# A change to a kernel

A Trainium2 kernel in Tile. Each change is traced through the code before it is run; then its result is given, and at the end why.

## The inputs

From the reference program:

~~~python
D_MODEL = 1024
BATCH = 1
SEQ = 1024
DEPTH = 1
CHUNK = 64
Q_BLOCK = 128
HEAD_DIM = 64
FOX_HEADS = 8
SB_HEADS = 8
FOX_WIDTH = FOX_HEADS * HEAD_DIM
SB_WIDTH = SB_HEADS * HEAD_DIM
MIX_WIDTH = FOX_WIDTH + SB_WIDTH
IN_SPLITS = (FOX_WIDTH, FOX_WIDTH, FOX_WIDTH, FOX_WIDTH, FOX_HEADS,
             SB_WIDTH, SB_WIDTH, SB_WIDTH, SB_WIDTH)
IN_WIDTH = 4 * FOX_WIDTH + FOX_HEADS + 4 * SB_WIDTH
DEEPNORM_ALPHA = (2.0 * DEPTH) ** 0.25
DEEPNORM_BETA = (8.0 * DEPTH) ** -0.25
LN_EPS = 1e-5
kernel_name = "hybrid_fox_stickbreaking_deepnorm_adaln"
_drawn_inputs = setup_inputs
def setup_inputs(seed: int = 0) -> dict:
    key = jax.random.key(seed)
    ks = jax.random.split(key, 16)
    x = jax.random.normal(ks[0], (BATCH, SEQ, D_MODEL), jnp.float32)
    c = jax.random.normal(ks[1], (BATCH, D_MODEL), jnp.float32)
    w_ada = jax.random.normal(ks[2], (DEPTH, D_MODEL, 3 * D_MODEL), jnp.float32) * (0.5 * D_MODEL ** -0.5)
    b_ada = 0.02 * jax.random.normal(ks[3], (DEPTH, 3 * D_MODEL), jnp.float32)
    col_scale = []
    for idx, w in enumerate(IN_SPLITS):
        is_value = idx in (2, 6)
        col_scale.append(jnp.full((w,), DEEPNORM_BETA if is_value else 1.0, jnp.float32))
    col_scale = jnp.concatenate(col_scale)
    w_in = jax.random.normal(ks[4], (DEPTH, D_MODEL, IN_WIDTH), jnp.float32) * (D_MODEL ** -0.5) * col_scale
    b_f = 2.0 + 0.5 * jax.random.normal(ks[5], (DEPTH, FOX_HEADS), jnp.float32)
    w_out = jax.random.normal(ks[6], (DEPTH, MIX_WIDTH, D_MODEL), jnp.float32) * (MIX_WIDTH ** -0.5) * DEEPNORM_BETA
    ln_g = 1.0 + 0.02 * jax.random.normal(ks[7], (DEPTH, D_MODEL), jnp.float32)
    ln_b = 0.02 * jax.random.normal(ks[8], (DEPTH, D_MODEL), jnp.float32)
    return {"x": x, "c": c, "w_ada": w_ada, "b_ada": b_ada, "w_in": w_in, "b_f": b_f,
            "w_out": w_out, "ln_g": ln_g, "ln_b": ln_b}
def setup_inputs(seed=0):
    import zlib
    import numpy as np
    out = dict(_drawn_inputs(seed))
    spreads = {}
    factors = {'b_ada': 8.0, 'b_f': 64.0, 'ln_g': 8.19, 'ln_b': 8.56}
    for name, (base, spread) in spreads.items():
        noise = np.random.default_rng([zlib.crc32(name.encode()), seed]).standard_normal(out[name].shape)
        drawn = base * np.exp(spread * noise) if base else spread * noise
        out[name] = __import__('jax').numpy.asarray(drawn.astype(out[name].dtype))
    for name, factor in factors.items():
        out[name] = (out[name] * factor).astype(out[name].dtype)
    return out
~~~

## The kernel

This version passes the check below.

~~~python
from contextlib import ExitStack
import concourse.bass as bass
import concourse.tile as tile
from concourse import mybir
from concourse.masks import make_identity
from concourse._compat import with_exitstack
F32 = mybir.dt.float32
F32R = mybir.dt.float32r
AF = mybir.ActivationFunctionType
ALU = mybir.AluOpType
P = 128
SEQ = 1024
D = 1024
NB = 8
NPAIR = 8
HD = 64
EPS = 1e-5
ALPHA = 2.0 ** 0.25
SCALE = HD ** -0.5
MASKED = -1.0e30
BIG = 3.0e38
@with_exitstack
def tile_hybrid_layer(
    ctx: ExitStack,
    tc: tile.TileContext,
    x: bass.AP,
    c_t: bass.AP,
    b_ss: bass.AP,
    b_gate: bass.AP,
    w_ss: bass.AP,
    w_gate: bass.AP,
    w_qkg: bass.AP,
    w_vf: bass.AP,
    w_v: bass.AP,
    b_f: bass.AP,
    w_out: bass.AP,
    ln_g: bass.AP,
    ln_b: bass.AP,
    out: bass.AP,
):
    nc = tc.nc
    cp = ctx.enter_context(tc.tile_pool(name="const", bufs=1))
    sb = ctx.enter_context(tc.tile_pool(name="sb", bufs=1))
    ps = ctx.enter_context(tc.tile_pool(name="ps", bufs=1, space=bass.MemoryType.PSUM))
    dr = ctx.enter_context(tc.tile_pool(name="dr", bufs=1, space=bass.MemoryType.DRAM))
    def big(tag, bufs, name, dt=F32, shape=None):
        return sb.tile(shape or [P, 1024], dt, tag=tag, bufs=bufs, name=name)
    def att_tile(name, dt=F32):
        return big("att", 6, name, dt)
    def pt_tile(name, dt=F32R, shape=None):
        return big("pt", 3, name, dt, shape or [P, 2, 1024])
    def acc_tile(name):
        return ps.tile([P, 512], F32, tag="acc", bufs=2, name=name)
    def pv_tile(name, which=0):
        return ps.tile([P, 512], F32, tag=f"pv{which}", bufs=1, name=name)
    def t_tile(name):
        return ps.tile([P, 512], F32, tag="T", bufs=2, name=name)
    def s_tile(name):
        return ps.tile([P, 2, 512], F32, tag="S", bufs=1, name=name)
    RING = 5
    WARM = (4, 1, 1, 0, 0)
    NORM_ON = {6: nc.vector, 7: nc.vector}
    FLOG = 4
    FROW = 8
    GATE = 10
    SPACE = 5
    BEHIND = 1
    def after(*instructions):
        stack = ExitStack()
        for i in instructions:
            stack.enter_context(tc.issue_after(i.ins))
        return stack
    ident = cp.tile([P, P], F32, tag="ident", name="ident")
    make_identity(nc, ident)
    causal = cp.tile([P, P], F32, tag="causal", name="causal")
    nc.gpsimd.memset(causal, 0.0)
    nc.gpsimd.affine_select(out=causal, in_=causal, pattern=[[-1, P]], base=0,
                            channel_multiplier=1, compare_op=ALU.is_ge, fill=MASKED)
    ones = cp.tile([P, 1], F32, tag="ones", name="ones")
    nc.gpsimd.memset(ones, 1.0)
    half = cp.tile([P, 1], F32R, tag="half", name="half")
    nc.gpsimd.memset(half.bitcast(F32), 0.5)
    qz = [[cp.tile([P, P], F32R, tag=f"qz{h}{b}", name=f"qz{h}{b}") for b in range(2)] for h in range(2)]
    for h in range(2):
        for t in qz[h]:
            nc.gpsimd.memset(t.bitcast(F32), 0.0)
    gate = cp.tile([P, D], F32, tag="gate", name="gate")
    mhalf = cp.tile([P, 1], F32, tag="mhalf", name="mhalf")
    nc.gpsimd.memset(mhalf, -0.5)
    y_dr = dr.tile([NPAIR, P, SEQ], F32, tag="y_dr", name="y_dr")
    wo_dr = dr.tile([2, NPAIR, P, D], F32, tag="wo_dr", name="wo_dr")
    f_dr = dr.tile([8, SEQ], F32, tag="f_dr", name="f_dr")
    def raw_tile(name):
        return sb.tile([P, 528], F32, tag="wraw", bufs=2, name=name)
    def ring_w(key):
        return [sb.tile([P, 528], F32R, tag=tag, bufs=RING, name=f"{tag}_{key}") for tag in ("whi", "wlo")]
    def fetch_w(key, src, n, scale=None, home=None):
        raw = raw_tile(f"raw_{key}")[:, :n]
        nc.sync.dma_start(raw, src)
        if scale is not None:
            nc.gpsimd.tensor_tensor(raw, raw, scale, op=ALU.mult)
        hi, lo = home or ring_w(key)
        nc.gpsimd.tensor_scalar(hi[:, :n], raw, 1.0, 1.0, op0=ALU.mult, op1=ALU.mult)
        nc.gpsimd.tensor_tensor(lo[:, :n], raw, hi.bitcast(F32)[:, :n], op=ALU.subtract)
        return hi, lo
    def fetch_half(p, m, h):
        return fetch_w(f"{p}_{m}_{h}", w_qkg[p, m, h], 512)
    def fetch_m(p, m):
        return [fetch_half(p, m, h) for h in range(2)]
    E = mybir.EngineType
    pe_order = tc.manual_schedule(engines={E.PE})
    pe_order.__enter__()
    start_order = tc.manual_schedule(engines={E.SP})
    start_order.__enter__()
    c_sb = cp.tile([P, NB], F32, tag="c_sb", name="c_sb")
    xt, wss_sb, late_x = [], [], []
    def load_x(t):
        if t == 6:
            late_x.append(pt_tile("x_67", F32))
        xi = att_tile(f"x_{t}") if t < 6 else late_x[0][:, t - 6, :]
        nc.sync.dma_start(xi, x[t * P:(t + 1) * P, :])
        xt.append(xi)
    def load_ss(kb):
        t = sb.tile([P, 2, D], F32, tag="v", bufs=3, name=f"wss_{kb}")
        for a in ((0, 1), (1, 2)) if kb < 6 else ((0, 2),):
            nc.sync.dma_start(t[:, a[0]:a[1], :], w_ss[kb, :, a[0]:a[1], :])
        wss_sb.append(t)
    bss_sb = cp.tile([P, NB, 2], F32, tag="bss", name="bss_sb")
    nc.scalar.dma_start(c_sb, c_t)
    nc.scalar.dma_start(bss_sb, b_ss)
    for t in range(2):
        load_x(t)
    nc.gpsimd.tensor_scalar_add(bss_sb[:, :, 0], bss_sb[:, :, 0], 1.0)
    cm = cp.tile([P, NB], F32, tag="cm", name="cm")
    sc = cp.tile([P, NB], F32, tag="sc", name="sc")
    nc.scalar.activation(cm, c_sb, AF.Sigmoid)
    nc.gpsimd.tensor_tensor(sc, cm, c_sb, op=ALU.mult)
    sc_all = s_tile("sc_all")
    def busy(n, acc):
        for _ in range(n):
            nc.tensor.matmul(acc.rearrange("p (a b) -> p a b", a=4), ident,
                             ident.rearrange("p (a b) -> p a b", a=1).to_broadcast([P, 4, P]),
                             start=True, stop=True)
    busy(WARM[0], sc_all[:, 0, :])
    for kt in range(NB):
        nc.tensor.matmul(sc_all[:, kt // 4, kt % 4 * P:][:, :P], sc[:, kt:kt + 1].to_broadcast([P, P]), ident,
                         start=True, stop=True)
    powed = [None]
    def ln_finish(st, name):
        mv = sb.tile([P, 2], F32, tag="mv", bufs=3, name=f"mv_{name}")
        nc.vector.bn_aggr(mv, st)
        rs = sb.tile([P, 2], F32, tag="rs", bufs=3, name=f"rs_{name}")
        nc.gpsimd.tensor_scalar_add(rs[:, 0:1], mv[:, 1:2], EPS)
        powed[0] = nc.gpsimd.tensor_tensor(rs[:, 0:1], rs[:, 0:1], mhalf, op=ALU.pow)
        return mv, rs
    def ln_stats(src, name):
        st = sb.tile([P, 3, 6], F32, tag="st", bufs=3, name=f"st_{name}")[:, :2, :]
        nc.vector.bn_stats(st[:, 0, :], src[:, 0:512])
        nc.vector.bn_stats(st[:, 1, :], src[:, 512:1024])
        return ln_finish(st, name)
    u_hi = [big(f"u{kb}", 1, f"uh_{kb}", F32R) for kb in range(NB)]
    u_lo = [big(f"v{kb}", 1, f"ul_{kb}", F32R) for kb in range(NB)]
    modc = cp.tile([P, NB, 2], F32, tag="modc", name="modc")
    norm = {}
    def norm_stats(t):
        mv, rs = norm[t] = ln_stats(xt[t], f"a{t}")
        if t not in NORM_ON:
            nc.gpsimd.tensor_scalar(rs[:, 1:2], mv[:, 0:1], rs[:, 0:1], -1.0, op0=ALU.mult, op1=ALU.mult)
    def norm_x(t, a=0, b=D):
        mv, rs = norm[t]
        xs = xt[t][:, a:b]
        if t in NORM_ON:
            return NORM_ON[t].tensor_scalar(xs, xs, mv[:, 0:1], rs[:, 0:1], op0=ALU.subtract, op1=ALU.mult)
        return nc.scalar.activation(xs, xs, AF.Identity, scale=rs[:, 0:1], bias=rs[:, 1:2])
    turn_of = []
    def in_turn(make, *args):
        with after(*turn_of):
            turn_of[:] = [make(*args)]
        return turn_of[0]
    def mod_part(kb, i):
        w = wss_sb[kb][:, i, :].rearrange("p (a b) -> p a b", a=2)
        return nc.vector.tensor_tensor_reduce(out=w, in0=sc_all, in1=w, op0=ALU.mult, op1=ALU.add, scale=1.0,
                                              scalar=bss_sb[:, kb, i:i + 1], accum_out=modc[:, kb, i:i + 1])
    def mod_terms(kb, parts=(0, 1)):
        for i in parts:
            in_turn(mod_part, kb, i)
    xT = {}
    def u_turn(kb, a=0, b=512, tp=None, tiles=None):
        tp = xT[kb, a] = tp or t_tile(f"xT_{kb}_{a}")
        for t in tiles or range(a // P, b // P):
            nc.tensor.transpose(tp[:, t * P - a:t * P - a + P], xt[t][:, kb * P:(kb + 1) * P], ident)
    def u_round(kb, a=0, b=512):
        full = xT[kb, a][:, :b - a]
        nc.scalar.activation(u_hi[kb][:, a:b], full, AF.Identity, scale=modc[:, kb, 0:1], bias=modc[:, kb, 1:2])
        return nc.scalar.activation(full, full, AF.Identity, scale=modc[:, kb, 0:1], bias=modc[:, kb, 1:2])
    def u_split(kb):
        full = raw_tile(f"u_full_{kb}")[:, :512]
        psum = xT.pop((kb, 0))[:, :512]
        s, b = (modc[:, kb, i:i + 1] for i in range(2))
        nc.scalar.activation(u_hi[kb][:, :512], psum, AF.Identity, scale=s, bias=b)
        last = nc.scalar.activation(full, psum, AF.Identity, scale=s, bias=b)
        nc.gpsimd.tensor_tensor(u_lo[kb][:, :512], full, u_hi[kb].bitcast(F32)[:, :512], op=ALU.subtract)
        return last
    def u_rest(kb, a=0, b=512):
        return nc.vector.tensor_tensor(u_lo[kb][:, a:b], xT.pop((kb, a))[:, :b - a],
                                       u_hi[kb].bitcast(F32)[:, a:b], op=ALU.subtract)
    def evac_q(p, ch, acc, qst, heads):
        s = slice(ch * 512, ch * 512 + 512)
        for h in heads:
            r = slice(h * HD, h * HD + HD)
            o = slice((1 - h) * HD, (1 - h) * HD + HD)
            nc.scalar.activation(qst[h][r, s], acc[r, :], AF.Copy, scale=SCALE)
            nc.vector.scalar_tensor_tensor(qst[h][o, s], acc[r, :], SCALE, qst[h].bitcast(F32)[r, s],
                                           op0=ALU.mult, op1=ALU.subtract)
    def evac_k(p, ch, acc, kst, klo, heads):
        s = slice(ch * 512, ch * 512 + 512)
        for h in heads:
            r = slice(h * HD, h * HD + HD)
            o = slice((1 - h) * HD, (1 - h) * HD + HD)
            first = nc.scalar.copy(kst[h][r, s], acc[r, :])
            if ch == 1 and p in (2, 4, 6):
                key_casts[:] = [first]
            kf = kst[h].bitcast(F32)
            nc.sync.dma_start(kf[o, s], kf[r, s])
            last = nc.vector.tensor_tensor(klo[r, s], acc[r, :], kf[r, s], op=ALU.subtract)
        return first, last
    def evac_g(p, ch, acc, sg):
        s = slice(ch * 512, ch * 512 + 512)
        nc.scalar.activation(sg[:, s], acc, AF.Tanh, scale=0.5)
        nc.vector.scalar_tensor_tensor(sg[:, s], sg[:, s], 1.0, acc, op0=ALU.add, op1=ALU.mult)
    def m_step(acc, tiles, kt, ch):
        hi, lo = tiles[kt // 4]
        c = slice((kt % 4) * P, (kt % 4) * P + P)
        s = slice(ch * 512, ch * 512 + 512)
        nc.tensor.matmul(acc, hi[:, c], u_hi[kt][:, s], start=(kt == 0), stop=False)
        nc.tensor.matmul(acc, hi[:, c], u_lo[kt][:, s], start=False, stop=False)
        nc.tensor.matmul(acc, lo[:, c], u_hi[kt][:, s], start=False, stop=(kt == NB - 1))
    qst, kst, klo, sgt, vt = {}, {}, {}, {}, {}
    key_casts = []
    def make_q(p):
        qst[p] = [big("q", 4, f"q_{p}_{h}", F32R) for h in range(2)]
    def make_k(p):
        kst[p] = [big("k", 4, f"k_{p}_{h}", F32R) for h in range(2)]
        klo[p] = big("kl", 2, f"kl_{p}", F32R)
    def make_g(p):
        sgt[p] = big("sg", 2, f"sg_{p}")
    def evac_m(p, m, ch, acc, heads=(0, 1)):
        if m == 0:
            evac_q(p, ch, acc, qst[p], heads)
        elif m == 1:
            return evac_k(p, ch, acc, kst[p], klo[p], heads)
        else:
            evac_g(p, ch, acc, sgt[p])
    def gen_m(p, m):
        tiles = fetch_m(p, m)
        yield
        (make_q, make_k, make_g)[m](p)
        for ch in ((1, 0) if m == 2 and p >= 4 else (0, 1)):
            acc = acc_tile(f"m_{p}_{m}_{ch}")
            for kt in range(NB):
                m_step(acc, tiles, kt, ch)
                if kt == NB - 1:
                    evac_m(p, m, ch, acc)
                if kt % 2 == 1:
                    yield
    fsb = cp.tile([P, 8, NB], F32, tag="fsb", name="fsb")
    flf = cp.tile([P, 1 + 8 * NB], F32, tag="flf", name="flf")
    nc.gpsimd.memset(flf[:, 0:1], 0.0)
    later = cp.tile([P, 8, NB], F32, tag="later", name="later")
    nc.gpsimd.memset(later, 1.0)
    nc.gpsimd.memset(later[:, :, 0:1], 0.0)
    def make_v(g):
        for p in (2 * g, 2 * g + 1):
            vt[p] = sb.tile([P, NB, 256], F32R, tag="v", bufs=3, name=f"v_{p}")
    def v_tile(g, t, acc, quarters):
        n = 264 if g == 1 else 256
        ts_ = slice(t * P, (t + 1) * P)
        for kt in range(NB):
            hi, lo = quarters[kt // 2]
            s = slice((kt % 2) * n, (kt % 2) * n + n)
            nc.tensor.matmul(acc[:, :n], u_hi[kt][:, ts_], hi[:, s], start=(kt == 0), stop=False)
            nc.tensor.matmul(acc[:, :n], u_lo[kt][:, ts_], hi[:, s], start=False, stop=False)
            nc.tensor.matmul(acc[:, :n], u_hi[kt][:, ts_], lo[:, s], start=False, stop=(kt == NB - 1))
            if kt == 3:
                yield
        for i in range(2):
            v4 = vt[2 * g + i].rearrange("p t (x c) -> p t x c", c=HD)
            a4 = acc[:, i * P:(i + 1) * P].rearrange("p (x c) -> p x c", c=HD)
            nc.scalar.copy(v4[:, t, 0::3, :], a4)
            nc.vector.tensor_tensor(v4[:, t, 1:3, :], a4, v4.bitcast(F32)[:, t, 0::3, :],
                                    op=ALU.subtract)
        if g == 1:
            nc.vector.tensor_tensor(fsb[:, :, t], acc[:, 256:264], bf_sb, op=ALU.add)
        yield
    def gen_v(g, quarters=None, tiles=range(NB)):
        n = 264 if g == 1 else 256
        if quarters is None:
            quarters = []
            for h in range(4):
                src = w_vf[h] if g == 1 else w_v[g - (g > 1), h]
                quarters.append(fetch_w(f"v{g}_{h}", src, 2 * n))
        yield
        if g:
            make_v(g)
        for t in tiles:
            yield from v_tile(g, t, acc_tile(f"v_{g}_{t}"), quarters)
    def gen_forget():
        ff = fsb.rearrange("p h t -> p (h t)")
        ab = cp.tile([P, 64], F32, tag="fab", name="fab")
        lf = flf[:, 1:]
        nc.vector.scalar_tensor_tensor(ab, ff, -1.0, ff, op0=ALU.mult, op1=ALU.max)
        nc.scalar.activation(ab, ab, AF.Exp, scale=-1.0)
        nc.scalar.activation(ab, ab, AF.Ln, bias=1.0)
        for _ in range(FLOG):
            yield
        with after(*lows):
            nc.vector.scalar_tensor_tensor(lf, ff, 0.0, ab, op0=ALU.min, op1=ALU.subtract)
        pre = ff
        nc.vector.tensor_tensor_scan(pre, flf[:, 0:64], later.rearrange("p h t -> p (h t)"), initial=0.0,
                                     op0=ALU.add, op1=ALU.mult)
        for _ in range(FROW):
            yield
        scratch = att_tile("fscratch")
        tri, fr = scratch[:, :P], scratch[:64, P:2 * P]
        nc.gpsimd.memset(tri, 1.0)
        nc.gpsimd.affine_select(out=tri, in_=tri, pattern=[[1, P]], base=0,
                                channel_multiplier=-1, compare_op=ALU.is_ge, fill=0.0)
        fp = t_tile("fcum")[:, :64]
        nc.tensor.matmul(fp, tri, lf, start=True, stop=False)
        nc.tensor.matmul(fp, ones.to_broadcast([P, P]), pre, start=False, stop=True)
        fc = cp.tile([P, 64], F32, tag="fab", name="fc")
        nc.scalar.activation(fc, fp, AF.Copy, scale=-1.0)
        yield
        ft = t_tile("frow")[:64, :P]
        nc.tensor.transpose(ft, fc, ident)
        nc.scalar.copy(fr, ft)
        nc.sync.dma_start(f_dr.rearrange("h (t p) -> (h t) p", p=P), fr)
        yield
    fb = {}
    def load_fb(hh):
        fb[hh] = att_tile(f"fb_{hh}")
        nc.scalar.dma_start(fb[hh], f_dr[hh:hh + 1, :].to_broadcast([P, SEQ]))
    st_w, st_pt = {}, {}
    zq = {}
    turn = [0, 0]
    def att_query(u):
        p, h, i = u
        zq[u] = z = qz[h][turn[h] % 2]
        turn[h] += 1
        r = slice(h * HD, h * HD + HD)
        nc.scalar.copy(z[r, :], qst[p][h].bitcast(F32)[r, i * P:i * P + P])
    masks, scaled, lows = [], [], []
    def att_causal(u):
        p, h, i = u
        if p >= 4:
            if not masks:
                masks.append(pv_tile("causal_ps", 1)[:, :P])
                nc.vector.tensor_copy(masks[0], causal)
            f = fb[2 * (p - 4) + h]
            dg = slice(i * P, i * P + P)
            nc.vector.tensor_tensor(f[:, dg], f[:, dg], masks[0], op=ALU.add)
    def att_scores(u, following):
        p, h, i = u
        z = zq.pop(u)
        ke = (i + 1) * P
        ns = 1 if ke <= 512 else 2
        w = ke // ns
        qs = slice(i * P, i * P + P)
        if p >= 4:
            f = fb[2 * (p - 4) + h]
        S = s_tile(f"S_{p}_{h}_{i}")
        for s in range(ns):
            ks = slice(s * w, s * w + w)
            nc.tensor.matmul(S[:, s, :w], qst[p][h][:, qs], kst[p][h][:, ks], start=True, stop=False)
            nc.tensor.matmul(S[:, s, :w], z, klo[p][:, ks], start=False, stop=True)
        v3 = lambda a: a[:, :ke].rearrange("p (a b) -> p a b", a=ns)
        if p >= 4:
            a = att_tile(f"a_{p}_{h}_{i}")
            nm = sb.tile([P, 1], F32, tag="nm", bufs=4, name=f"nm_{p}_{h}_{i}")
            l = sb.tile([P, 1], F32, tag="l", bufs=4, name=f"l_{p}_{h}_{i}")
            with after(*lows):
                nc.vector.tensor_tensor_reduce(out=v3(a), in0=S[:, :ns, :w], in1=v3(f),
                                               op0=ALU.add, op1=ALU.min, scale=-1.0, scalar=BIG,
                                               accum_out=nm)
            if following:
                att_causal(following)
            nc.scalar.activation(a[:, :ke], a[:, :ke], AF.Exp, scale=-1.0, bias=nm, accum_out=l)
            nc.vector.reciprocal(l, l)
            scaled[:] = [*scaled[-3:],
                         nc.gpsimd.tensor_scalar(a[:, :ke], a[:, :ke], l, 1.0, op0=ALU.mult, op1=ALU.mult)]
            st_w[u] = a
        else:
            kp = att_tile(f"kp_{p}_{h}_{i}")
            be = att_tile(f"be_{p}_{h}_{i}")
            with after(*key_casts):
                nc.scalar.activation(v3(kp), S[:, :ns, :w], AF.Sigmoid, scale=-1.0)
            key_casts.clear()
            last_act = nc.scalar.activation(v3(be), S[:, :ns, :w], AF.Sigmoid)
            lo = max(ke - 512, 0)
            rv = kp[:, lo:ke][:, ::-1]
            last_dve = nc.vector.tensor_tensor_scan(rv, rv, floor[:, :ke - lo], initial=0.0,
                                                    op0=ALU.mult, op1=ALU.max)
            if lo:
                rv = kp[:, :lo][:, ::-1]
                last_dve = nc.vector.tensor_tensor_scan(rv, rv, floor[:, P:P + 1].to_broadcast([P, lo]),
                                                        initial=kp[:, lo:lo + 1], op0=ALU.mult, op1=ALU.max)
            nc.gpsimd.tensor_tensor(be[:, :ke - 1], be[:, :ke - 1], kp[:, 1:ke], op=ALU.mult)
            nc.gpsimd.memset(be[:, ke - 1:ke], 0.0)
            st_w[u] = be
            return last_act, last_dve
    def att_transpose(u, between=()):
        p, h, i = u
        a = st_w.pop(u)
        j, qo = i // 2, (i % 2) * P
        for g in range((i // 4) + 1):
            n = min(4, i + 1 - 4 * g)
            if (p, h, j, g) not in st_pt:
                st_pt[p, h, j, g] = pt_tile(f"pt_{p}_{h}_{j}_{g}", F32R, [P, 2, 4, 256])
            hi, lo = (st_pt[p, h, j, g][:, x] for x in range(2))
            tp = t_tile(f"T_{p}_{h}_{i}_{g}")
            for b in range(n):
                kb = 4 * g + b
                nc.tensor.transpose(tp[:, b * P:(b + 1) * P], a[:, kb * P:(kb + 1) * P], ident)
            t3 = tp[:, :n * P].rearrange("p (a b) -> p a b", a=n)
            nc.scalar.copy(hi[:, :n, qo:qo + P], t3)
            lows[:] = [nc.vector.tensor_tensor(lo[:, :n, qo:qo + P], t3, hi.bitcast(F32)[:, :n, qo:qo + P],
                                               op=ALU.subtract)]
            while between:
                att_pv(*between.pop(0))
    y_last = []
    def att_pv(p, h, j):
        acc = pv_tile(f"pv_{p}_{h}_{j}")
        last = 2 * j + 1
        acc2 = acc.rearrange("p (a b) -> p a b", a=2)
        for kb in range(last + 1):
            pt = st_pt[p, h, j, kb // 4][:, :, kb % 4]
            q0 = P if kb == last else 0
            nc.tensor.matmul(acc2[:, :, q0:], vt[p][:, kb, h * P:(h + 1) * P], pt[:, :, q0:],
                             start=(kb == 0), stop=(kb == last))
        r = slice(h * HD, h * HD + HD)
        o = slice((1 - h) * HD, (1 - h) * HD + HD)
        qs = slice(j * 256, j * 256 + 256)
        ty = sb.tile([P, 512], F32, tag="ty", bufs=2, name=f"ty_{p}_{h}_{j}")
        tm, yt = ty[:, :256], ty[:, 256:]
        nc.scalar.copy(tm[r, :], acc[o, :256])
        nc.vector.tensor_tensor(yt[r, :], acc[r, :256], tm[r, :], op=ALU.add)
        nc.vector.tensor_tensor(yt[r, :], acc[r, 256:], yt[r, :], op=ALU.add)
        nc.gpsimd.tensor_tensor(yt[r, :], yt[r, :], sgt[p][r, qs], op=ALU.mult)
        if p == NPAIR - 1:
            if not y_last:
                y_last.extend([big("sg", 2, "y7h", F32R), big("kl", 2, "y7l", F32R)])
            yh, yl = y_last
            nc.scalar.copy(yh[r, qs], yt[r, :])
            nc.gpsimd.tensor_tensor(yl[r, qs], yt[r, :], yh.bitcast(F32)[r, qs], op=ALU.subtract)
        else:
            nc.sync.dma_start(y_dr[p, r, qs], yt[r, :])
    def chain(gens):
        for g in gens:
            yield from g
    def beside(main, side):
        for x_ in main:
            next(side, None)
            yield
        for _ in side:
            pass
    START = ((0, 0), (0, 1), (0, 2), (1, 0), (1, 1))
    NW = 4
    xt_early = t_tile("xT_early")
    acc0 = [t_tile("st_q0"), acc_tile("st_k0"), acc_tile("st_g0"), pv_tile("st_q1"), pv_tile("st_k1", 1)]
    raw_w, split, split_at, used, early_w = {}, {}, {}, [0], []
    raws = []
    def start_raw(n):
        if used[0] % 2 == 0:
            raws.append(big("qk"[len(raws) // 4], 4, f"raws_{len(raws)}"))
        a = used[0] % 2 * 512
        used[0] += n
        return raws[-1][:, a:a + n * 512]
    def load_w4(kb, n=1):
        raw = start_raw(n).rearrange("p (m c) -> p m c", m=NW)
        src = w_qkg.rearrange("p m h k c -> (p m) h k c")[0:NW, kb // 4, :, kb % 4 * P:(kb % 4 + n) * P]
        nc.sync.dma_start(raw, src.rearrange("m k c -> k m c"))
        for d in range(n):
            raw_w["k", kb + d] = raw[:, :, d * P:(d + 1) * P]
    def load_w1(h, raw=None):
        raw = start_raw(1) if raw is None else raw
        nc.sync.dma_start(raw, w_qkg[START[NW][0], START[NW][1], h])
        raw_w["h", h] = raw.rearrange("p (m c) -> p m c", m=4)
    def start_split(key):
        if key[0] == "h" or key[1] < 3:
            hi, lo = ring_w("st" + key[0] + str(key[1]))
        else:
            if key[1] == 3:
                early_w.append(pt_tile("hw_34"))
            elif key[1] == 5:
                early_w.append(pt_tile("hw_56"))
            home = (early_w[-1][:, (key[1] - 3) % 2, :] if key[1] < 7 else big("sg", 2, "hw_7", F32R))
            hi, lo = home[:, :512], home[:, 512:]
        split[key] = hi, lo
        h3, l3 = (t[:, :512].rearrange("p (m c) -> p m c", m=4) for t in (hi, lo))
        split_at[key] = (nc.scalar.copy(h3, raw_w[key]),
                         nc.gpsimd.tensor_tensor(l3, raw_w[key], h3.bitcast(F32), op=ALU.subtract))
    def start_steps(ns, accs, kb, a=0, b=512, parts=(0, 1), ends=None):
        first, last = ends or (kb == 0, kb == NB - 1)
        s = slice(a, b)
        w = {}
        for n in ns:
            hi, lo = split[("k", kb) if n < NW else ("h", kb // 4)]
            at = n if n < NW else kb % 4
            w[n] = hi[:, at * P:at * P + P], lo[:, at * P:at * P + P]
        if 0 in parts:
            for i in range(2):
                for n in ns:
                    nc.tensor.matmul(accs[n], w[n][i], u_hi[kb][:, s], start=(first and i == 0), stop=False)
        if 1 in parts:
            for n in ns:
                nc.tensor.matmul(accs[n], w[n][0], u_lo[kb][:, s], start=False, stop=last)
    for t in range(2, 4):
        load_x(t)
    load_ss(0)
    load_w4(0)
    load_ss(1)
    load_w4(1)
    load_w1(0)
    load_ss(2)
    load_w4(2)
    load_ss(3)
    load_w4(3)
    load_w1(1)
    for t in range(4):
        norm_stats(t)
        if t:
            norm_x(t - 1)
    FIRST = 256
    norm_x(3, 0, FIRST)
    mod_terms(0)
    for t in range(4):
        u_turn(0, tp=xt_early, tiles=(t,))
        u_turn(1, tp=acc0[NW], tiles=(t,))
        busy(WARM[1 + t], acc0[NW - 1])
    start_split(("k", 0))
    rounded = u_split(0)
    mod_terms(1)
    with after(rounded):
        norm_x(3, FIRST, D)
    with after(rounded):
        start_split(("k", 1))
    load_ss(4)
    load_w4(4, 2)
    for p in range(2):
        make_q(p)
        make_k(p)
    ALL = range(NW + 1)
    v0_w, v0_raw = {}, {}
    spare = big("sg", 2, "v0_w2", F32R)
    v0_home = {2: (spare[:, :512], spare[:, 512:]),
               3: [sb.tile([P, 512], F32R, tag="ty", bufs=2, name=f"v0_w3_{x}") for x in range(2)]}
    def v0_load(n):
        if n == 0:
            home = sb.tile([P, 4, 512], F32R, tag="v", bufs=3, name="v0_home")
            v0_home.update({m: (home[:, 2 * m], home[:, 2 * m + 1]) for m in range(2)})
        v0_raw[n] = start_raw(1)
        nc.sync.dma_start(v0_raw[n], w_v[0, n])
    def v0_split(n):
        hi, lo = v0_w[n] = v0_home[n]
        nc.scalar.copy(hi, v0_raw[n])
        nc.gpsimd.tensor_tensor(lo, v0_raw[n], hi.bitcast(F32), op=ALU.subtract)
    for kb in range(NB):
        last = kb == NB - 1
        if last:
            start_steps(ALL[:2], acc0, kb)
            for n in range(2):
                evac_m(*START[n], 0, acc0[n])
            start_steps(ALL[2:], acc0, kb)
            break
        start_steps(ALL[:4], acc0, kb, parts=(0,))
        if kb == 0:
            u_turn(2, tp=xt_early)
        elif kb > 1:
            u_turn(kb + 1, tp=xt_early)
        with after(split_at["k", kb + 1][0]):
            rounded = u_split(kb + 1) if kb == 0 else u_round(kb + 1)
        if kb == 0:
            with after(rounded):
                start_split(("h", 0))
            mod_terms(2)
        else:
            parts = range(2 if kb + 2 < NB else 0)
            mod_terms(kb + 2, parts[:1])
            rest = in_turn(u_rest, kb + 1)
            mod_terms(kb + 2, parts[1:])
        if kb == 0:
            start_steps(ALL[:4], acc0, kb, parts=(1,))
        elif kb == 1:
            start_steps(ALL[:4], acc0, kb, parts=(1,))
            for k in range(2):
                start_steps(ALL[4:], acc0, k)
        else:
            start_steps(ALL[4:], acc0, kb, parts=(0,))
            start_steps(ALL, acc0, kb, parts=(1,))
        if kb + 2 < NB:
            start_split(("k", kb + 2))
        if kb == 2:
            start_split(("h", 1))
        if kb + 5 < NB:
            load_ss(kb + 5)
            if kb == 0:
                load_w4(6, 2)
        if kb == 2:
            for n in range(2):
                v0_load(n)
            load_x(4)
            for n in range(2, 4):
                v0_load(n)
            for t in range(5, NB):
                load_x(t)
        if kb == 5:
            with after(*split_at["k", NB - 1]):
                for n in range(4):
                    v0_split(n)
            norm_stats(4)
            norm_stats(5)
            norm_x(4)
            norm_x(5)
        if kb == 6:
            with after(rest):
                for t in (6, 7):
                    norm_stats(t)
                    norm_x(t)
            make_v(0)
    wg = {}
    def load_gate(kt):
        wg[kt] = att_tile(f"wg_{kt}")
        nc.sync.dma_start(wg[kt], w_gate[kt])
    def gate_term(kt, h):
        s = slice(h * 512, h * 512 + 512)
        if kt == 0:
            nc.vector.tensor_scalar(gate[:, s], wg[kt][:, s], sc[:, 0:1], None, op0=ALU.mult)
        else:
            nc.vector.scalar_tensor_tensor(gate[:, s], wg[kt][:, s], sc[:, kt:kt + 1], gate[:, s],
                                           op0=ALU.mult, op1=ALU.add)
    def gen_gate():
        b = att_tile("bg")
        nc.sync.dma_start(b, b_gate.to_broadcast([P, D]))
        for _ in range(GATE):
            yield
        parts = []
        for h in range(2):
            s = slice(h * 512, h * 512 + 512)
            hi, lo = (t[:, :512] for t in ring_w(f"gate_{h}"))
            nc.gpsimd.tensor_scalar(hi, gate[:, s], 1.0, 1.0, op0=ALU.mult, op1=ALU.mult)
            nc.gpsimd.tensor_tensor(lo, gate[:, s], hi.bitcast(F32), op=ALU.subtract)
            parts.append((hi, lo))
            for _ in range(2):
                yield
        for h in range(2):
            s = slice(h * 512, h * 512 + 512)
            gp = t_tile(f"gate_{h}")
            for i, part in enumerate(parts[h]):
                nc.tensor.matmul(gp, half.to_broadcast([P, P]), part, start=(i == 0), stop=(i == 1))
            nc.vector.scalar_tensor_tensor(gate[:, s], b[:, s], 0.5, gp, op0=ALU.mult, op1=ALU.add)
            yield
    def late_round(kb):
        u_turn(kb, 512, 1024)
        return u_round(kb, 512, 1024), u_rest(kb, 512, 1024)
    make_g(0)
    late_acc = s_tile("st_late")
    def v_first(t, acc):
        for _ in v_tile(0, t, acc, v0_w):
            pass
    v_first(0, late_acc[:, 0, :])
    v_first(1, t_tile("v_0_1"))
    for kt in range(4):
        load_gate(kt)
    v_first(2, late_acc[:, 1, :])
    with after(*late_round(0)):
        evac_m(*START[2], 0, acc0[2])
    rounded = late_round(1)
    v_first(3, acc_tile("v_0_3"))
    acc1 = [late_acc[:, 0, :], late_acc[:, 1, :], acc_tile("st_g0b")]
    evacs = [(3, 0), (3, 1), (4, 0), (4, 1)]
    for kb in range(NB):
        if kb + 2 < NB:
            rounded = late_round(kb + 2)
        start_steps(range(3), acc1, kb, 512, 1024)
        if kb < NB - 1:
            with after(rounded[1]):
                gate_term(kb, 0)
                gate_term(kb, 1)
        if kb < 4:
            load_gate(kb + 4)
        if kb < len(evacs):
            n, h = evacs[kb]
            with after(*rounded):
                evac_m(*START[n], 0, acc0[n], (h,))
    v0_w.update((n, fetch_w(f"v0_{n}b", w_v[0, n], 512)) for n in (2, 3))
    held = att_tile("st_held")
    first = nc.scalar.copy(held[:, :512], acc1[0])
    last = nc.vector.tensor_copy(held[:, 512:], acc1[1])
    with after(first, last):
        evac_m(*START[2], 1, acc1[2])
    with after(last):
        gate_term(NB - 1, 0)
        gate_term(NB - 1, 1)
    floor = pv_tile("floor", 1)
    nc.vector.memset(floor[:, P:], 0.0)
    nc.vector.tensor_copy(floor[:, :P], ident[:, ::-1])
    def gen_rest():
        accs = {n: acc_tile(f"st_{n}b") for n in (3, 4)}
        order_of = {3: (3, 4, 5, 6, 7, 0, 1, 2), 4: range(NB)}
        for n in (3, 4):
            for j, kb in enumerate(order_of[n]):
                start_steps((n,), accs, kb, 512, 1024, ends=(j == 0, j == NB - 1))
                if j == NB - 1:
                    evac_m(*START[n], 1, accs[n])
                if j % 2:
                    yield
    bf_sb = cp.tile([P, 8], F32, tag="bf", name="bf_sb")
    nc.sync.dma_start(bf_sb, b_f.to_broadcast([P, 8]))
    start_order.__exit__(None, None, None)
    wo = {}
    def load_wo(pr):
        hi = big(f"u{pr}", 1, f"woh_{pr}", F32R)
        lo = big(f"v{pr}", 1, f"wol_{pr}", F32R)
        nc.sync.dma_start(hi.bitcast(F32), wo_dr[0, pr])
        nc.sync.dma_start(lo.bitcast(F32), wo_dr[1, pr])
        wo[pr] = (hi, lo)
    def gen_split_out():
        for pr in range(NPAIR):
            for h in range(2):
                s = slice(h * 512, h * 512 + 512)
                with after(*scaled[BEHIND:BEHIND + 1]):
                    hi, lo = fetch_w(f"o{pr}_{h}", w_out[pr * P:(pr + 1) * P, s], 512, gate[:, s])
                nc.sync.dma_start(wo_dr[0, pr, :, s], hi.bitcast(F32)[:, :512])
                nc.sync.dma_start(wo_dr[1, pr, :, s], lo.bitcast(F32)[:, :512])
                for _ in range(SPACE):
                    yield
    lgb = {}
    def load_ln():
        lgb[0] = sb.tile([P, 2, D], F32, tag="v", bufs=3, name="lngb")
        nc.sync.dma_start(lgb[0][:, 0, :], ln_g.to_broadcast([P, D]))
        nc.sync.dma_start(lgb[0][:, 1, :], ln_b.to_broadcast([P, D]))
    y_t = {}
    def load_y(t):
        ts_ = slice(t * P, (t + 1) * P)
        for p0, n in ((0, 4), (4, 3)):
            raw = raw_tile(f"yr_{t}_{p0}")[:, :n * P]
            nc.sync.dma_start(raw.rearrange("p (a q) -> p a q", q=P),
                              y_dr[p0:p0 + n, :, ts_].rearrange("a p q -> p a q"))
            hi, lo = y_t[t, p0 // 4] = ring_w(f"y_{t}_{p0}")
            nc.gpsimd.tensor_scalar(hi[:, :n * P], raw, 1.0, 1.0, op0=ALU.mult, op1=ALU.mult)
            nc.gpsimd.tensor_tensor(lo[:, :n * P], raw, hi.bitcast(F32)[:, :n * P], op=ALU.subtract)
    o_acc = {}
    OUT_ORDER = (6, 7, 4, 5, 2, 3, 0, 1)
    def groups(t):
        return ((0, 512), (512, 832), (832, 1024)) if t == OUT_ORDER[-1] else ((0, 512), (512, 1024))
    def o_step(t, h, pr):
        if pr == 0:
            o_acc[t, h] = (t_tile if h == 2 else acc_tile)(f"o_{t}_{h}")
        acc = o_acc[t, h]
        if pr == NPAIR - 1:
            yh, yl = (v[:, t * P:(t + 1) * P] for v in y_last)
        else:
            yh, yl = (v[:, pr % 4 * P:][:, :P] for v in y_t[t, pr // 4])
        hi, lo = wo[pr]
        s = slice(*groups(t)[h])
        acc = acc[:, :s.stop - s.start]
        nc.tensor.matmul(acc, yh, hi[:, s], start=(pr == 0), stop=False)
        nc.tensor.matmul(acc, yl, hi[:, s], start=False, stop=False)
        nc.tensor.matmul(acc, yh, lo[:, s], start=False, stop=(pr == NPAIR - 1))
    res = {}
    def o_half(t, h):
        ts_ = slice(t * P, (t + 1) * P)
        s = slice(*groups(t)[h])
        ng = len(groups(t))
        if h == 0:
            xr = big("k", 4, f"xr_{t}")
            nc.sync.dma_start(xr, x[ts_, :])
            res[t] = (att_tile(f"r_{t}"), xr, sb.tile([P, 3, 6], F32, tag="st", bufs=3, name=f"st_b{t}")[:, :ng, :])
        r, xr, st = res[t]
        last = t == OUT_ORDER[-1]
        acc = o_acc[t, h][:, :s.stop - s.start]
        to = acc if last else r[:, s]
        nc.vector.scalar_tensor_tensor(to, xr[:, s], ALPHA, acc, op0=ALU.mult, op1=ALU.add)
        nc.vector.bn_stats(st[:, h, :], to)
        if h == ng - 1:
            mv, rs = ln_finish(st, f"b{t}")
            cuts = [slice(*g) for g in groups(t)]
            mid = [o_acc[t, j][:, :c.stop - c.start] if last else r[:, c] for j, c in enumerate(cuts)]
            def first(j):
                nc.vector.scalar_tensor_tensor(mid[j], mid[j], mv[:, 0:1], lgb[0][:, 0, cuts[j]],
                                               op0=ALU.subtract, op1=ALU.mult)
            def second(j):
                nc.vector.scalar_tensor_tensor(r[:, cuts[j]], mid[j], rs[:, 0:1], lgb[0][:, 1, cuts[j]],
                                               op0=ALU.mult, op1=ALU.add)
                (nc.scalar if j == 2 else nc.sync).dma_start(out[ts_, cuts[j]], r[:, cuts[j]])
            if not last:
                for j in range(2):
                    first(j)
                    second(j)
                return
            for j in (1, 0, 2):
                first(j)
            c = cuts[1]
            nc.scalar.activation(r[:, c], mid[1], AF.Copy, scale=rs[:, 0:1])
            nc.gpsimd.tensor_tensor(r[:, c], r[:, c], lgb[0][:, 1, c], op=ALU.add)
            nc.sync.dma_start(out[ts_, c], r[:, c])
            for j in (0, 2):
                second(j)
    def gen_out_first(t):
        for h in range(2):
            for pr in range(NPAIR - 1):
                o_step(t, h, pr)
                yield
    def gen_out_last(t):
        for h in range(2):
            o_step(t, h, NPAIR - 1)
            o_half(t, h)
            yield
    def gen_out(t):
        for h in range(len(groups(t))):
            for pr in range(NPAIR):
                o_step(t, h, pr)
                if pr == NPAIR - 1:
                    o_half(t, h)
                yield
    def gen_last_g(p):
        tiles = fetch_m(p, 2)
        yield
        make_g(p)
        accs = [acc_tile(f"m_{p}_2_{ch}") for ch in range(2)]
        for kt in range(NB):
            for ch in (1, 0):
                m_step(accs[ch], tiles, kt, ch)
            if kt == NB - 1:
                for ch in (1, 0):
                    evac_m(p, 2, ch, accs[ch])
            load_wo(kt)
            yield
    fillers = chain([
        beside(chain([gen_rest(), gen_v(0, v0_w, range(4, NB)), gen_m(1, 2)]), gen_gate()),
        gen_m(2, 0), gen_m(2, 1), gen_v(1),
        beside(chain([gen_m(2, 2), gen_m(3, 0), gen_m(3, 1), gen_m(3, 2)]), gen_forget()),
        gen_m(4, 0), gen_m(4, 1), gen_v(2),
        beside(chain([gen_m(4, 2), gen_m(5, 0), gen_m(5, 1), gen_m(5, 2),
                      gen_m(6, 0), gen_m(6, 1), gen_v(3), gen_m(6, 2),
                      gen_m(7, 0), gen_m(7, 1)]), gen_split_out()),
        gen_last_g(7),
    ])
    FILL = (26, 36, 34, 34, 36, 36, 29, 8)
    LEAD = 2
    LAG = 2
    W0 = 100.0
    OUT0 = 4
    TAIL = (2, 2, 2, 2, 2, 2, 4, 4, 4, 4, 8)
    G7 = 6
    HELD = {4: (1, 1), 5: (0, 0), 6: (1, 0), 10: (0, 1)}
    FIRST_UNITS = 5
    YLOAD = (6, 9, 12, 14, 16)
    done = [0]
    def fill(want):
        while done[0] < want:
            done[0] += 1
            next(fillers, None)
    def order(p):
        if p == 0:
            return [(p, h, i + d) for i in (0, 4) for h in range(2) for d in range(4)]
        if p < 4:
            return [(p, h, i) for h in range(2) for i in range(NB)]
        if p < NPAIR - 1:
            return [(p, h, i) for h in range(2) for i in reversed(range(NB))]
        return [(p, h, i + d) for i in reversed(range(0, NB, 2)) for h in range(2) for d in (1, 0)]
    units = [u for p in range(NPAIR) for u in order(p)]
    want = [0.0]
    for p in range(NPAIR):
        size = [W0 + u[2] + 1 for u in order(p)]
        if p == 0:
            size[:FIRST_UNITS] = [1.5 * w for w in size[:FIRST_UNITS]]
        if p == NPAIR - 1:
            size = [1] * G7 + [0] * (16 - G7)
        for w in size:
            for _ in range(2):
                want.append(want[-1] + FILL[p] * w / (2 * sum(size)))
    want += [want[-1]] * 16
    seen = set()
    ready = []
    LAST = 16 * (NPAIR - 1)
    tail = chain([gen_out_first(6), gen_out_last(6)] + [gen_out(t) for t in OUT_ORDER[1:]])
    fill(2)
    for k in range(len(units) + LAG + 1):
        if k < len(units):
            if k == 16 * 4 - 1:
                load_fb(0)
                load_fb(1)
            if k == 0:
                att_query(units[0])
            issued = att_scores(units[k], units[k + 1] if k + 1 < len(units) else None)
            if k == 16 * 4 - 1:
                att_causal(units[k + 1])
            if k in HELD:
                m, h = HELD[k]
                with after(*issued):
                    evac_m(0, m, 1, held[:, m * 512:(m + 1) * 512], (h,))
            if k + 1 < len(units):
                att_query(units[k + 1])
            p, h, i = units[k]
            if 4 <= p < NPAIR - 1 and i == 0:
                load_fb(2 * (p - 4) + h + 2)
        fill(want[2 * k + LEAD + 1])
        if LAG <= k < len(units) + LAG:
            u = units[k - LAG]
            att_transpose(u, ready)
            seen.add(u)
            if (u[0], u[1], u[2] ^ 1) in seen:
                ready.append((u[0], u[1], u[2] // 2))
        while k >= len(units) + LAG and ready:
            att_pv(*ready.pop(0))
        fill(want[2 * k + LEAD + 2])
        if k >= LAST + OUT0:
            for _ in range(TAIL[min(k - LAST - OUT0, len(TAIL) - 1)]):
                next(tail, None)
        if k == LAST:
            load_y(6)
            load_ln()
        for i, d in enumerate(YLOAD):
            if k == LAST + d:
                load_y(OUT_ORDER[i + 1])
    for t in OUT_ORDER[1 + len(YLOAD):]:
        load_y(t)
    for _ in tail:
        pass
    pe_order.__exit__(None, None, None)
_OUTS = [((1024, 1024), 'float32')]
def _layout(i):
    import numpy as np
    w_ada, b_ada, w_in, w_out = (np.asarray(i[k])[0] for k in ('w_ada', 'b_ada', 'w_in', 'w_out'))
    a = {}
    a['x'] = np.asarray(i['x'])[0]
    a['c_t'] = np.asarray(i['c']).reshape(8, 128).T
    a['b_ss'] = np.stack([b_ada[1024:2048].reshape(8, 128), b_ada[:1024].reshape(8, 128)], 2).transpose(1, 0, 2)
    a['b_gate'] = b_ada[None, 2048:]
    ss = np.stack([w_ada[:, 1024:2048], w_ada[:, :1024]], 0).reshape(2, 1024, 8, 128)
    a['w_ss'] = ss.transpose(2, 3, 0, 1)
    a['w_gate'] = w_ada[:, 2048:].reshape(8, 128, 1024)
    base = {'q': (2056, 0), 'k': (2568, 512), 'v': (3080, 1024), 'g': (3592, 1536)}
    def cols(n, p):
        o = base[n][p // 4] + (p % 4) * 128
        return w_in[:, o:o + 128]
    m = np.stack([np.stack([cols(n, p) for n in 'qkg'], 0) for p in range(8)], 0)
    a['w_qkg'] = m.reshape(8, 3, 2, 4, 128, 128).transpose(0, 1, 2, 4, 3, 5).reshape(8, 3, 2, 128, 512)
    def quarter(w):
        n = w.shape[1]
        return w.reshape(4, 2, 128, n).transpose(0, 2, 1, 3).reshape(4, 128, 2 * n)
    v = [np.concatenate([cols('v', 2 * g), cols('v', 2 * g + 1)], 1) for g in range(4)]
    a['w_vf'] = quarter(np.concatenate([v[1], w_in[:, 2048:2056]], 1))
    a['w_v'] = np.stack([quarter(v[g]) for g in (0, 2, 3)], 0)
    a['b_f'] = np.asarray(i['b_f'])
    a['w_out'] = np.concatenate([w_out[512:], w_out[:512]], 0)
    a['ln_g'] = np.asarray(i['ln_g'])
    a['ln_b'] = np.asarray(i['ln_b'])
    return a
def kernel(**inputs):
    import numpy as _np
    import concourse.bacc as _bacc
    import concourse.tile as _tile
    from concourse import mybir as _mybir
    from concourse.bass_utils import run_bass_kernel_spmd as _run
    nc = _bacc.Bacc("TRN2", target_bir_lowering=False, num_devices=1, dynamic_dma_scratch_size=2048)
    arrays, args = {}, []
    for name, v in _layout(inputs).items():
        a = _np.ascontiguousarray(v)
        arrays[f"in_{name}_dram"] = a
        args.append(nc.dram_tensor(f"in_{name}_dram", a.shape, _mybir.dt.from_np(a.dtype), kind="ExternalInput").ap())
    for i, (shape, dtype) in enumerate(_OUTS):
        dt = _mybir.dt.from_np(_np.dtype(dtype))
        args.append(nc.dram_tensor(f"out_{i}_dram", shape, dt, kind="ExternalOutput").ap())
    with _tile.TileContext(nc, schedule_with_timeline_sim=True) as tc:
        tile_hybrid_layer(tc, *args)
    r = _run(nc, [arrays], core_ids=[0])
    return r.results[0]["out_0_dram"].reshape(1, 1024, 1024)
~~~

## The check

Each version is built for the chip and then run in the instruction-level simulator with its race detector on. The run must end, and the outputs must be finite and agree with the reference within bounds. A version can fail by a data race, a semaphore race, a deadlock, NaN or inf, wrong values, a read of memory that it has not written, or a refusal by the build. The simulator fills memory that was never written with NaN and refuses most reads of bytes that still belong to an earlier tile. Tile gives a tile its slot at its first write; tiles of one tag take their slots in the order in which the code first writes them, while other ready work may be reordered; a deadlock over slots is found when the kernel is built.

## Change 1, to the kernel above

~~~diff
--- before.py
+++ after.py
@@ -827,14 +827,14 @@
         tiles = fetch_m(p, 2)
         yield
         make_g(p)
-        accs = [acc_tile(f"m_{p}_2_{ch}") for ch in range(2)]
-        for kt in range(NB):
-            for ch in (1, 0):
+        accs = {ch: acc_tile(f"m_{p}_2_{ch}") for ch in (1, 0)}
+        for n in range(NB):
+            for kt, ch in ([(0, 1 - n), (1, 1 - n)] if n < 2 else [(n, 1), (n, 0)]):
                 m_step(accs[ch], tiles, kt, ch)
-            if kt == NB - 1:
+            if n == NB - 1:
                 for ch in (1, 0):
                     evac_m(p, 2, ch, accs[ch])
-            load_wo(kt)
+            load_wo(n)
             yield
     fillers = chain([
         beside(chain([gen_rest(), gen_v(0, v0_w, range(4, NB)), gen_m(1, 2)]), gen_gate()),
@@ -852,7 +852,7 @@
     W0 = 100.0
     OUT0 = 4
     TAIL = (2, 2, 2, 2, 2, 2, 4, 4, 4, 4, 8)
-    G7 = 6
+    G7 = 5
     HELD = {4: (1, 1), 5: (0, 0), 6: (1, 0), 10: (0, 1)}
     FIRST_UNITS = 5
     YLOAD = (6, 9, 12, 14, 16)
@@ -887,6 +887,14 @@
     tail = chain([gen_out_first(6), gen_out_last(6)] + [gen_out(t) for t in OUT_ORDER[1:]])
     fill(2)
     for k in range(len(units) + LAG + 1):
+        if LAG <= k < len(units) + LAG:
+            u = units[k - LAG]
+            att_transpose(u, ready)
+            seen.add(u)
+            if (u[0], u[1], u[2] ^ 1) in seen:
+                ready.append((u[0], u[1], u[2] // 2))
+        while k >= len(units) + LAG and ready:
+            att_pv(*ready.pop(0))
         if k < len(units):
             if k == 16 * 4 - 1:
                 load_fb(0)
@@ -905,15 +913,6 @@
             p, h, i = units[k]
             if 4 <= p < NPAIR - 1 and i == 0:
                 load_fb(2 * (p - 4) + h + 2)
-        fill(want[2 * k + LEAD + 1])
-        if LAG <= k < len(units) + LAG:
-            u = units[k - LAG]
-            att_transpose(u, ready)
-            seen.add(u)
-            if (u[0], u[1], u[2] ^ 1) in seen:
-                ready.append((u[0], u[1], u[2] // 2))
-        while k >= len(units) + LAG and ready:
-            att_pv(*ready.pop(0))
         fill(want[2 * k + LEAD + 2])
         if k >= LAST + OUT0:
             for _ in range(TAIL[min(k - LAST - OUT0, len(TAIL) - 1)]):
~~~

### Trace

1. The hunks in order.
 - `gen_last_g`: `accs` becomes a dict built for ch 1, then 0 (tag `acc`, 2 PSUM banks). The (kt, ch) order changes, and `load_wo(n)` touches tags `u{n}`, `v{n}` (bufs=1).
 - `G7` goes from 6 to 5 and alters `want` for p=7.
 - `att_transpose`, `seen`, `ready` and the trailing `att_pv` move ahead of `att_scores` (tags `T`, `pt`, `pv0`, `ty`, list `lows`).
 - `fill(want[2 * k + LEAD + 1])` goes.

2. Does each accumulator of `gen_last_g` still see a full group? n=0 gives (0,1),(1,1). n=1 gives (0,0),(1,0). n=2 gives (2,1),(2,0), and n=7 gives (7,1),(7,0). Each channel receives kt 0..7 once, with `start=(kt == 0)` first and `stop` at 7. The two accumulators are full 512-column fp32 tiles in separate banks, so the bit clearing that the Trainium skill's "PSUM — Partial Sum Buffer" page gives for a group's first matmul cannot reach the other group. The evacuation at n=7 follows both last steps.

3. `load_wo(0)` runs at n=0 and writes `woh_0` and `wol_0` into tags `u0` and `v0`. At n=1, `m_step(accs[0], tiles, 0, 0)` still reads `u_hi[0][:, 0:512]` and `u_lo[0]`. Is the old tile overwritten? The new tile obtains its slot only at its first write, once the old tile is released, and that release depends on every accessor, the n=1 matmuls included. The DMA therefore waits.

4. Can that wait close a cycle? The SP manual schedule ended at `start_order.__exit__`, so SP may issue other ready work. The n=1 matmuls need `hi`, `lo`, the u tiles and the second `acc` slot, none of which comes from `woh_0`. The first reader of `wo[0]` is `o_step` in the tail, later in PE order. The start phase shows the same shape: `load_ss(3)`, fourth tile of tag `v` with bufs=3, is written before `mod_terms(0)` reads `wss_0`, even with SP in manual order. For u1, both uses come by n=1, before `load_wo(1)`. No cycle here.

5. `att_pv` now runs before the fills of its own iteration. Are `vt` and `sgt` written first? Filler calls: `gen_rest` 8, `gen_v(0)` 9 (total 17), `gen_m(1,2)` 9 (26), `gen_m(2,0)`, `gen_m(2,1)` (44), `gen_v(1)` 17 (61). At the end of iteration k, done is the ceiling of `want` after k+2 units.
 - p=0: the first pv to read t above 3 is (0,0,2), ready at k=11 and issued at k=12. After k=11, want is 26*1606.5/1927.5 = 21.7, done 22, beyond the 17 needed.
 - p=1: `sgt[1]` is complete at 26, long before k=20.
 - p=2: pv at k=36; want is 62+34*5/16, about 72.5. `gen_m(2,2)` ends at 70.
 - p=3: pv at k=52; want is about 106.5, needing 97.

6. The descending heads need all of V at once.
 - p=4: (4,0,3) goes at k=68. `gen_m(4,0..1)` ends at 115, `gen_v(2)` at 132, and the ch 1 gate evacuation is call 137. After k=67, want is 130+36*530/1672 = 141.4, done 142.
 - p=5: the ch 1 gate is call 164 and the stage begins at 166.
 - p=6: `gen_v(3)` ends at 203 and the ch 1 gate is call 208. After k=99, want is 202+29*0.317 = 211.2, done 212.

 Every read has its writer earlier in the code.

7. p=7 is the tight case. `gen_m(7,1)` ends at 230, the fetch of `gen_last_g` is call 231, and step n is call 232+n, so both gate channels are evacuated in call 239. Unit 113 is transposed at k=115, making (7,0,3) ready; its pv runs in k=116 before that iteration's fill. After k=115, want[234] covers 117 units: 231 + 5*1.6 = 239. Could rounding lose a call? A value of 238.9999 still makes `done[0] < want` true at 238, so done becomes 239; slightly above 239 makes a harmless `next(fillers, None)`. `make_g(7)` and both writes to `sgt[7]` precede the read.

8. Scores and queries: `att_scores(k)` sees the fills ended in iteration k-1, as before, so `qst` and `kst` are as early as they were. `att_query(units[112])` at k=111 sees want 231, past 230. The `HELD` evacuations keep their place relative to scores.

9. Tile slots. Tag `att` has 6: previously `be_{k-2}` stayed live across the writes of `kp_k` and `be_k`; now its transposes come first on PE. In the p=0 stretch, `held`, `bg`, `be_{k-1}`, `kp_k`, `be_k` make five. Around p=4 and later, two or three `fb` tiles plus `a` tiles have one fewer live. Tag `pt` (3): the third tile is written, then `between` issues the older pv, then the fourth; that internal sequence is untouched. `sg` goes sg_6, sg_7, then `y7h` at k=116; sg_6 is last read by (6,1,0) at k=114, so its slot frees.

10. Same-engine edges. `after(*lows)` now names the subtraction of unit k-2 instead of k-3. That instruction depends on transposes already earlier in PE order and on a prior pv, never on scores k. `scaled` and `key_casts` point backwards as well. The removed fill took no explicit wait with it; the work runs in the next fill call.

11. Tail: `load_wo(7)` is in call 239, by k=115, and the first tail step is k=116. `o_step(6,0,7)` comes at k=122 (12 steps in k=116..121), after (7,1,3) at k=118. The last pair is ready at k=129 and its pv runs at k=130 in the moved `while`, ahead of the remaining tail. No operand, engine or shape is new.

12. The riskiest access is `load_wo(0)` writing `u0` and `v0` ahead of the n=1 reads; the release rule on `big(f"u{pr}", 1, ...)` orders it, and nothing those matmuls need lies behind it. Second is `sgt[7]` at k=116, closed by `G7 = 5` giving 239 calls. The forecast is a pass, with the remaining doubt on the builder's slot search.

Verdict before the run: it passes the check (chance of passing: 88 in 100).

### Result

The version passed the check. It also gave the right result on a Trainium2 chip.

## Why change 1 passed

A near version read memory that it had not written, or went out of bounds:

~~~text
RuntimeError: Attempt to read data for sbuf tensor sg_7_6501 (id: 799) accessed memory that's potentially conflicting with
  - sg_6_5843 (line 47, id: 707)
~~~

From that version to this one:

~~~diff
--- before.py
+++ after.py
@@ -853,5 +853,5 @@
     OUT0 = 4
     TAIL = (2, 2, 2, 2, 2, 2, 4, 4, 4, 4, 8)
-    G7 = 6
+    G7 = 5
     HELD = {4: (1, 1), 5: (0, 0), 6: (1, 0), 10: (0, 1)}
     FIRST_UNITS = 5
~~~

The place most easily broken is the first pair of the last stage. Units 112 and 113 make (7,0,3) ready at k=115, and the moved block runs its `att_pv` at the top of k=116, before that iteration's fill. It reads `sgt[p][r, qs]`. `sg_7` is first written by `evac_m(p, 2, ch, accs[ch])`, which belongs to filler call 239: the earlier fillers end at 230, the fetch is 231, and steps n=0 to 7 are 232 to 239.

The stage starts at 231, the sum of the first seven `FILL` entries. With `G7 = 5` each unit adds 8/5. After k=115 five units count, 231+8=239, so the write precedes the read.

With `G7 = 6`, five units add 6.67. `want` is 237.67 and `done` is 238. Step n=7 has not run, so the multiply reads an unwritten `sg_7`. The near run's message names exactly that tile, potentially conflicting with `sg_6`. The two versions differ only in `G7`. The message does not name the reading instruction; it is likely that Pool multiply in `att_pv`. The rule comes from the code's call order and the stated check: a tile's slot comes at its first write, and most reads of bytes that still belong to an earlier tile are refused.

The trace in hindsight. The forecast was right. Step 7 decided it: the recount gives 239 calls needed, 239 reached after k=115, and the read in k=116. Step 12 names `sgt[7]` only second and ranks `load_wo(0)` first, but states the closing line correctly. The trace did not compute the 238 that `G7 = 6` would give.

The counts in steps 5, 6 and 11 recount correctly: 17, 26, 70, 97, 137, 164, 208, and `o_step(6,0,7)` at k=122. 

The result settles the doubts about slots in step 9, the possible cycle in step 4 and the builder's slot search in step 12: the build finished and the run ended. The version also gave the right result on the chip.

To carry over. When a consumer is moved ahead of the fill calls in a software-paced kernel, count the generator calls up to the producer's last write of what the consumer reads and compare them with the calls made by the end of the previous iteration. Do this for the last stage in particular, where the pacing constant differs.
